# A change to a kernel

A Trainium2 kernel in Tile. Each change is traced through the code before it is run; then its result is given, and at the end why.

## The inputs

From the reference program:

~~~python
D_MODEL = 1024
BATCH = 1
SEQ = 1024
DEPTH = 2
N_MIXERS = 2
GRID_W = 64
EPS = 1e-6
ATT_HEADS = 8
ATT_KV_HEADS = 2
ATT_HEAD_DIM = 128
ATT_GROUP = ATT_HEADS // ATT_KV_HEADS
ATT_Q_BLOCK = 128
ROPE_THETA = 10000.0
ATT_Q_W = ATT_HEADS * ATT_HEAD_DIM
ATT_KV_W = ATT_KV_HEADS * ATT_HEAD_DIM
ATT_IN_W = 2 * ATT_Q_W + 2 * ATT_KV_W
GDN_QK_HEADS = 8
GDN_V_HEADS = 16
GDN_DK = 128
GDN_DV = 128
GDN_CONV = 5
GDN_CHUNK = 64
GDN_QK_W = GDN_QK_HEADS * GDN_DK
GDN_V_W = GDN_V_HEADS * GDN_DV
GDN_CONV_W = 2 * GDN_QK_W + GDN_V_W
GDN_IN_W = GDN_CONV_W + GDN_V_W + 4 * GDN_V_HEADS
D_FF = 2816
FFN_CONV = 3
kernel_name = "hybrid_axial_gqa_gated_deltanet_convffn_encoder"
_drawn_inputs = setup_inputs
def setup_inputs(seed: int = 0) -> dict:
    key = jax.random.key(seed)
    ks = jax.random.split(key, 24)
    n_attn = (DEPTH + N_MIXERS - 1) // N_MIXERS
    n_gdn = DEPTH // N_MIXERS
    f32 = jnp.float32
    def w(k, shape, fan_in):
        return jax.random.normal(k, shape, f32) * (fan_in ** -0.5)
    def gain(k, shape):
        return 1.0 + 0.02 * jax.random.normal(k, shape, f32)
    a_log = jnp.log(jax.random.uniform(ks[12], (n_gdn, 2, GDN_V_HEADS), f32, 1.0, 16.0))
    dt = jnp.exp(jax.random.uniform(ks[13], (n_gdn, 2, GDN_V_HEADS), f32,
                                    float(np.log(1e-3)), float(np.log(1e-1))))
    dt_bias = dt + jnp.log(-jnp.expm1(-dt))
    return {
        "x": jax.random.normal(ks[0], (BATCH, SEQ, D_MODEL), f32),
        "norm_mix": gain(ks[1], (DEPTH, D_MODEL)),
        "norm_ffn": gain(ks[2], (DEPTH, D_MODEL)),
        "norm_final": gain(ks[3], (D_MODEL,)),
        "attn_w_in": w(ks[4], (n_attn, D_MODEL, ATT_IN_W), D_MODEL),
        "attn_q_norm": gain(ks[5], (n_attn, ATT_HEAD_DIM)),
        "attn_k_norm": gain(ks[6], (n_attn, ATT_HEAD_DIM)),
        "attn_w_out": w(ks[7], (n_attn, ATT_Q_W, D_MODEL), ATT_Q_W),
        "gdn_w_in": w(ks[8], (n_gdn, D_MODEL, GDN_IN_W), D_MODEL),
        "gdn_conv_w": w(ks[9], (n_gdn, GDN_CONV, GDN_CONV_W), GDN_CONV),
        "gdn_conv_b": 0.02 * jax.random.normal(ks[10], (n_gdn, GDN_CONV_W), f32),
        "gdn_a_log": a_log,
        "gdn_dt_bias": dt_bias,
        "gdn_o_norm": gain(ks[14], (n_gdn, GDN_DV)),
        "gdn_w_out": w(ks[15], (n_gdn, GDN_V_W, D_MODEL), GDN_V_W),
        "ffn_w_up": w(ks[16], (DEPTH, D_MODEL, 2 * D_FF), D_MODEL),
        "ffn_conv_w": w(ks[17], (DEPTH, FFN_CONV, 2 * D_FF), FFN_CONV),
        "ffn_conv_b": 0.02 * jax.random.normal(ks[18], (DEPTH, 2 * D_FF), f32),
        "ffn_w_down": w(ks[19], (DEPTH, D_FF, D_MODEL), D_FF),
    }
def setup_inputs(seed=0):
    import zlib
    import numpy as np
    out = dict(_drawn_inputs(seed))
    spreads = {}
    factors = {'norm_mix': 3.372,
     'norm_final': 9.017,
     'attn_q_norm': 8.0,
     'attn_k_norm': 8.0,
     'gdn_conv_b': 3.17,
     'gdn_o_norm': 16.215,
     'norm_ffn': 4.991,
     'ffn_conv_b': 5.049}
    for name, (base, spread) in spreads.items():
        noise = np.random.default_rng([zlib.crc32(name.encode()), seed]).standard_normal(out[name].shape)
        drawn = base * np.exp(spread * noise) if base else spread * noise
        out[name] = __import__('jax').numpy.asarray(drawn.astype(out[name].dtype))
    for name, factor in factors.items():
        out[name] = (out[name] * factor).astype(out[name].dtype)
    return out
~~~

## The kernel

This version passes the check below. Parts that the changes do not touch are left out, as marked.

~~~python
# ... lines 1 to 4 stand in the diff
from concourse import mybir
from concourse.bass_utils import run_bass_kernel_spmd
F32 = mybir.dt.float32
F32R = mybir.dt.float32r
F16 = mybir.dt.float16
AF = mybir.ActivationFunctionType
ALU = mybir.AluOpType
AX = mybir.AxisListType
PSUM = bass.MemoryType.PSUM
DRAM = bass.MemoryType.DRAM
P = 128
S = 1024
D = 1024
KT = D // P
NC = S // P
NH = 8
EPS = 1e-6
NFF = 22
FF_GROUPS = (6, 6, 6, 4)
H2 = S // 2
HALVES = (slice(0, H2), slice(H2, S))
Q32 = [slice(32 * i, 32 * i + 32) for i in range(4)]
def flat(t):
    return t.rearrange("p a b -> p (a b)")
class Trunk:
    def __init__(self, ctx, tc, ap):
        self.tc, self.nc, self.ap = tc, tc.nc, ap
        nc = self.nc
        pool = lambda **k: ctx.enter_context(tc.tile_pool(**k))
# ... lines 34 to 40 stand in the diff
        self.power = self.const.tile([P, 16], F32, name="power")
        nc.vector.memset(self.power, -0.5)
        self.gain_mix = self.load("norm_mix", [P, 2, KT])
        self.gain_ffn = self.load("norm_ffn", [P, 2, KT])
        self.gain_final = self.load("norm_final", [P, KT])
    def load(self, name, shape, pool=None, src=None, bufs=None):
        t = (pool or self.const).tile(list(shape), F32, name=name, bufs=bufs)
        self.nc.sync.dma_start(out=t, in_=self.ap[name] if src is None else src)
        return t
    def big(self):
# ... lines 51 to 56 stand in the diff
            setattr(self, n, ctx.enter_context(self.tc.tile_pool(name=n, bufs=b, space=PSUM)))
        return ctx
    def spill(self, name, src, shape=(P, S)):
        t = self.dram.tile(list(shape), F32, name=name)
        self.nc.sync.dma_start(out=t, in_=src)
        return t
    def split(self, src, hi, lo):
        self.nc.scalar.copy(out=hi, in_=src)
        self.nc.vector.tensor_tensor(out=lo, in0=src, in1=hi.bitcast(F32), op=ALU.subtract)
    def weights(self, src):
        kt, n = src.shape[1], src.shape[2]
        step = H2 // n
        out = []
        for k in range(0, kt, step):
            c = min(step, kt - k)
            raw = self.wp.tile([P, H2], F32, name="w_raw", bufs=2)[:, :c * n]
            hi = self.wp.tile([P, H2], F32R, name="w_hi")[:, :c * n]
            lo = self.wp.tile([P, H2], F32R, name="w_lo")[:, :c * n]
            self.nc.sync.dma_start(out=raw, in_=src[:, k:k + c].rearrange("p k n -> p (k n)"))
            self.split(raw, hi, lo)
            out += [(hi[:, i * n:(i + 1) * n], lo[:, i * n:(i + 1) * n]) for i in range(c)]
        return out
    def dense(self, acc, w, ys, halves=HALVES):
        n = len(ys)
        one = len(halves) == 1
        for k, ((hi, lo), (yh, yl)) in enumerate(zip(w, ys)):
            for t, (a, y) in enumerate(((hi, yh), (hi, yl), (lo, yh))):
                for hs in halves:
                    self.nc.tensor.matmul(acc if one else acc[:, hs], lhsT=a, rhs=y[:, hs],
                                          start=(k == 0 and t == 0), stop=(k == n - 1 and t == 2))
    def pair(self, pool, tag="y", w=S):
        return (pool.tile([P, w], F32R, name=tag + "h"), pool.tile([P, w], F32R, name=tag + "l"))
    def rstd(self, tot, n, pool, tag="rs"):
        nc = self.nc
        w = tot.shape[-1]
        v, r = (pool.tile([P, w], F32, name=f"{tag}{i}_{w}", bufs=2) for i in range(2))
        nc.vector.tensor_scalar(out=v, in0=tot, scalar1=1.0 / n, scalar2=EPS, op0=ALU.mult, op1=ALU.add)
        nc.gpsimd.tensor_tensor(out=r, in0=v, in1=self.power[:, :w], op=ALU.pow)
        return r
    def lane_sums(self, acc, sq):
        for j in range(sq.shape[-1] // P):
            self.nc.tensor.matmul(acc[:, j:j + 1], lhsT=sq[:, j * P:(j + 1) * P], rhs=self.ones[:, 0:1],
                                  start=True, stop=True)
    def spread(self, r):
        bc = self.bank()
# ... lines 102 to 105 left out
    def norm(self, h, gain, tmp, ys=None, out=None):
        nc = self.nc
        for i, hs in enumerate(HALVES):
            ssq = None
            for k in range(KT):
                sq = tmp.tile([P, H2], F32, name="sq", bufs=3)
# ... lines 112 to 115 left out
            tot = self.bank()
            self.lane_sums(tot, ssq)
            bc = self.spread(self.rstd(tot[:, 0:H2 // P], D, tmp))
            for k in range(KT):
                y = tmp.tile([P, H2], F32, name="sq", bufs=3)
# ... lines 121 to 130 left out
        nc.scalar.copy(out=raw, in_=acc)
# ... lines 132 to 138 left out
    def attention(self):
        nc, tc, ap = self.nc, self.tc, self.ap
        w = ap["attn_in"]
        with ExitStack() as ctx, ExitStack() as kvs, self.banks(sp=4):
            kv = kvs.enter_context(tc.tile_pool(name="kv", bufs=1, side="right"))
            op = ctx.enter_context(tc.tile_pool(name="op", bufs=1))
            tmp = ctx.enter_context(tc.tile_pool(name="tmp", bufs=5))
            o = [op.tile([P, S], F32, name=f"o{h}") for h in range(NH)]
            gains = self.load("attn_gain", [P, 4], kv)
            ks = []
            vh = kv.tile([P, NC, 256], F32R, name="vh")
            vl = kv.tile([P, NC, 256], F32R, name="vl")
            scale = kv.tile([P, NH, NC], F32, name="scale")
            qd, gd = [], []
            with tc.tile_pool(name="yp", bufs=KT) as yp, tc.tile_pool(name="rp", bufs=1) as rp:
                for hs in HALVES:
                    for k in range(KT):
                        nc.sync.dma_start(out=o[k][:, hs], in_=ap["xT"][k][:, hs])
                self.cos = self.load("cos", [P, S], rp)
                self.sin = self.load("sin", [P, S], rp)
                ys = [self.pair(yp) for _ in range(KT)]
                self.norm(o, self.gain_mix[:, 0], tmp, ys)
                for j in range(2):
                    acc = self.big()
                    self.dense(acc, self.weights(w[NH + j]), ys)
                    sq = tmp.tile([P, S], F32, name="t")
                    r = self.rope(acc, gains[:, 2:3], gains[:, 3:4], sq, tmp)
                    kp = self.pair(kv, f"k{j}")
                    tot = self.bank()
                    self.lane_sums(tot, sq)
                    rk = self.rstd(tot[:, :NC], P, tmp)
                    for i, hs in enumerate(HALVES):
                        bc = self.spread(rk[:, 4 * i:4 * i + 4])
                        nc.vector.tensor_tensor(out=r[:, hs], in0=r[:, hs], in1=bc, op=ALU.mult)
                    self.split(r, *kp)
                    ks.append(kp)
                wv = self.weights(ap["attn_v"])
                for i in range(0, NC, 2):
                    acc = self.bank()
                    for t in range(2):
                        tok = slice((i + t) * P, (i + t + 1) * P)
                        for k, ((hi, lo), (yh, yl)) in enumerate(zip(wv, ys)):
                            for n, (a, b) in enumerate(((yh, hi), (yl, hi), (yh, lo))):
                                nc.tensor.matmul(acc[:, t * 256:(t + 1) * 256], lhsT=a[:, tok], rhs=b,
                                                 start=(k == 0 and n == 0), stop=(k == KT - 1 and n == 2))
# ... lines 184 to 190 left out
                for h in range(NH):
                    acc = self.big()
                    self.dense(acc, self.weights(w[h]), ys)
                    sq = tmp.tile([P, S], F32, name="t")
                    r = self.rope(acc, gains[:, 0:1], gains[:, 1:2], sq, tmp)
                    tot = self.bank()
# ... lines 197 to 200 left out
            with tc.tile_pool(name="qp", bufs=2) as qp, tc.tile_pool(name="pt", bufs=4) as ptp:
# ... lines 202 to 204 left out
            with tc.tile_pool(name="yp", bufs=KT) as yp:
                ys = [self.pair(yp) for _ in range(KT)]
# ... lines 207 to 211 left out
        for hs in HALVES:
# ... lines 213 to 215 left out
                r = tmp.tile([P, H2], F32, name="res", bufs=2)
                self.nc.sync.dma_start(out=r, in_=res(m)[:, hs])
                self.nc.vector.tensor_tensor(out=self.h[m][:, hs], in0=acc, in1=r, op=ALU.add)
    def heads(self, qd, gd, ks, vh, vl, scale, o, tmp, qp, ptp):
# ... lines 220 to 249 left out
        for g, (h, hs) in enumerate(groups):
# ... lines 251 to 256 left out
            for j in range(NC):
# ... lines 258 to 260 left out
                for i in range(4):
                    nc.tensor.transpose(out=pt[:, i * P:(i + 1) * P], in_=ps[g][i][:, j * P:(j + 1) * P],
                                        identity=self.ident)
# ... lines 264 to 269 left out
    def ffn_layer(self, layer):
        nc, tc, ap = self.nc, self.tc, self.ap
        with tc.tile_pool(name="yp", bufs=KT) as yp, tc.tile_pool(name="gp", bufs=6) as gp, \
                tc.tile_pool(name="tmp", bufs=5) as tmp, self.banks(sp=4):
            cw = self.load("ffn_cw", [P, 2 * NFF, 4], tmp, ap["ffn_cw"][layer], bufs=1)
            ys = [self.pair(yp) for _ in range(KT)]
            self.norm(self.h, self.gain_ffn[:, layer], tmp, ys)
            f0 = 0
            for gi, n in enumerate(FF_GROUPS):
# ... lines 279 to 302 left out
                else:
                    for hs in HALVES:
                        for m in range(KT):
                            acc = self.bank()
                            self.dense(acc, self.weights(w(m)), g, [hs])
                            nc.vector.tensor_tensor(out=self.h[m][:, hs], in0=acc, in1=self.h[m][:, hs], op=ALU.add)
                f0 += n
# ... lines 310 to 335 stand in the diff
            nc.scalar.activation(out=t[0], in_=t[0], func=AF.Exp, scale=-1.0)
            nc.vector.tensor_scalar(out=t[1], in0=t[0], scalar1=1.0, scalar2=None, op0=ALU.add)
            nc.scalar.activation(out=t[2], in_=t[1], func=AF.Ln)
            nc.vector.tensor_scalar(out=t[3], in0=t[1], scalar1=-1.0, scalar2=None, op0=ALU.add)
            nc.vector.tensor_tensor(out=t[0], in0=t[0], in1=t[3], op=ALU.subtract)
            nc.vector.reciprocal(out=t[1], in_=t[1])
            nc.vector.tensor_tensor(out=t[0], in0=t[0], in1=t[1], op=ALU.mult)
            nc.vector.tensor_tensor(out=t[0], in0=t[0], in1=t[2], op=ALU.add)
            sp = gt.tile([P, 2, 2, P], F32, name="sp")
            nc.vector.scalar_tensor_tensor(out=sp.rearrange("p a d m -> p (a d m)"), in0=xf, scalar=0.0, in1=t[0],
# ... lines 346 to 355 stand in the diff
                nc.tensor.matmul(tot[:, d * P:(d + 1) * P], lhsT=self.ones, rhs=g[:, d], start=True, stop=True)
            gc = gt.tile([P, 2, P], F32, name="gc")
            nc.vector.tensor_copy(out=flat(gc), in_=cum[:, :2 * P])
            self.egc, self.negc, self.ebias, self.egl, self.yds = (
                gp.tile([P, 2, P], F32, name=n) for n in ("egc", "negc", "ebias", "egl", "yds"))
# ... lines 361 to 364 left out
            nc.scalar.activation(out=flat(self.egl), in_=tot[:, :2 * P], func=AF.Exp)
            nc.vector.tensor_tensor(out=t[0][:, :2 * P], in0=tot[:, :2 * P], in1=flat(self.ebias), op=ALU.add)
            nc.scalar.activation(out=flat(self.yds), in_=t[0][:, :2 * P], func=AF.Exp)
            rows = self.bank()
            for d in range(2):
# ... lines 370 to 378 stand in the diff
        nc.scalar.activation(out=t, in_=acc, func=AF.Identity, scale=c[:, 2:3], bias=c[:, 5:6])
        for i, sh in ((0, -2), (1, -1), (3, 1), (4, 2)):
            o, a = (t[:, -sh:], acc[:, :S + sh]) if sh < 0 else (t[:, :S - sh], acc[:, sh:])
            nc.vector.scalar_tensor_tensor(out=o, in0=a, scalar=c[:, i:i + 1], in1=o, op0=ALU.mult, op1=ALU.add)
        nc.scalar.activation(out=t, in_=t, func=AF.Silu)
        return t
    def gdn_in(self, j, ys, tmp, dp):
        nc = self.nc
        w, cw = self.ap["gdn_in"], self.cw5
        pk = self.dram.tile([NC, P, 5, P], F32, name=f"pk{j}")
        self.pk.append(pk)
        def proj(i):
            acc = self.big()
            self.dense(acc, self.weights(w[i]), ys)
            return acc
# ... lines 394 to 444 stand in the diff
        return kks, qks
    def gate_rows(self, i, acc, tmp):
        z = tmp.tile([P, S], F32, name="t")
        self.nc.scalar.activation(out=z, in_=acc, func=AF.Silu)
# ... lines 449 to 481 stand in the diff
        self.negoff = self.load("negoff", [P, P], dp)
        self.lvl = self.load("lvl", [P, 2, 3, 32], dp)
        self.cw5 = self.load("gdn_cw", [P, 32, 6], dp)
        self.o_gain = self.load("gdn_gain", [P, 1], dp)
        half = {}
        for n, w in (("mask4", P), ("id32", 32), ("ident", P)):
            t = self.load(n, [P, w], dp) if n != "ident" else self.ident
# ... lines 489 to 499 stand in the diff
        every = lambda t: t.unsqueeze(1).broadcast_to([P, 16, t.shape[-1]])
        mms = lambda acc, l, r: [nc.tensor.matmul(acc[:, m], lhsT=l[:, m], rhs=r[:, m], start=True, stop=True)
                                 for m in range(16)]
        def plus(acc, l, r, base):
            for m in range(16):
# ... lines 505 to 524 stand in the diff
            acc = packed()
            plus(acc, bx, tp, id_all)
            tp = small("tp")
            nc.scalar.copy(out=flat(tp), in_=flat(acc))
        for lv in range(3):
# ... lines 530 to 539 left out
            tp = small("tp")
            nc.scalar.copy(out=flat(tp), in_=flat(acc))
        wk = dp.tile([P, 16, 32], F16, name="wk", bufs=1)
        nc.vector.transpose(out=flat(wk), in_=flat(tp))
        for q in Q32:
# ... lines 545 to 555 stand in the diff
        x64 = dp.tile([P, 16, 64], F16, name="x64", bufs=1)
        for h in range(2):
            ms = range(8 * h, 8 * h + 8)
# ... lines 559 to 565 stand in the diff
                nc.tensor.matmul(acc[b, m % 8], lhsT=w0[b, m, b], rhs=x64[b, m], start=True, stop=True)
# ... lines 567 to 668 stand in the diff
            yp = yps.enter_context(tc.tile_pool(name="yp", bufs=KT))
            ys = [self.pair(yp) for _ in range(KT)]
            xd = [self.spill(f"xd{k}", self.h[k]) for k in range(KT)]
            with tc.tile_pool(name="nt", bufs=1) as nt:
                self.norm(self.h, self.gain_mix[:, 1], nt, ys)
            self.hp.close()
            gp = right.enter_context(tc.tile_pool(name="gp", bufs=1, side="right"))
            self.gates(ys, gp)
# ... lines 677 to 697 stand in the diff
                for m in range(KT):
                    acc = self.big()
                    self.dense(acc, self.weights(ap["gdn_out"][m][:, k0:k1]), os)
                    r = tmp.tile([P, S], F32, name="t")
                    nc.sync.dma_start(out=r, in_=xd[m])
# ... lines 703 to 709 left out
            with tc.tile_pool(name="ot", bufs=2) as ot, self.banks(sp=4):
# ... lines 711 to 723 left out
    def run(self, out, start, stop):
# ... lines 725 to 732 left out
        if stop == 5:
            with tc.tile_pool(name="ft", bufs=1) as ft, self.banks(sp=4):
# ... lines 735 to 766 left out
    a["gdn_in"] = tiles(w[:, :48 * P], KT)
# ... lines 768 to 784 left out
    row, col = r[:, None] % 32, np.arange(32)[None, :]
# ... lines 786 to 797 left out
    col = np.tile(np.arange(64), 16).astype(f)
# ... lines 799 to 817 left out
~~~

## The check

Each version is built for the chip and then run in the instruction-level simulator with its race detector on. The run must end, and the outputs must be finite and agree with the reference within bounds. A version can fail by a data race, a semaphore race, a deadlock, NaN or inf, wrong values, a read of memory that it has not written, or a refusal by the build. The simulator fills memory that was never written with NaN and refuses most reads of bytes that still belong to an earlier tile. Tile gives a tile its slot at its first write; tiles of one tag take their slots in the order in which the code first writes them, while other ready work may be reordered; a deadlock over slots is found when the kernel is built.

## Change 1, to the kernel above

~~~diff
--- before.py
+++ after.py
@@ -1,4 +1,4 @@
-from contextlib import ExitStack
+from contextlib import ExitStack, contextmanager
 import numpy as np
 import concourse.bass as bass
 import concourse.tile as tile
@@ -34,7 +34,7 @@
         self.const = pool(name="const", bufs=1)
         self.dram = pool(name="dram", bufs=1, space=DRAM)
         self.mm = pool(name="mm", bufs=2, space=PSUM)
-        self.wp = pool(name="wp", bufs=4)
+        self.wp = pool(name="wp", bufs=3)
         self.ones = self.const.tile([P, P], F32, name="ones")
         nc.vector.memset(self.ones, 1.0)
         self.ident = self.load("ident", [P, P])
@@ -51,6 +51,13 @@
         return self.mm.tile([P, S], F32, name="mm")
     def bank(self):
         return self.sp.tile([P, H2], F32, name="sp")
+    @contextmanager
+    def ahead(self, n):
+        tc = self.tc
+        p = tc.cur_priority
+        q = tc.cur_priority = p - n * 100000
+        yield
+        tc.cur_priority = p + tc.cur_priority - q
     def banks(self, **bufs):
         ctx = ExitStack()
         for n, b in bufs.items():
@@ -310,26 +317,26 @@
     def gates(self, ys, gp):
         nc, tc, ap = self.nc, self.tc, self.ap
         with tc.tile_pool(name="gt", bufs=1) as gt:
+            rows = gt.tile([64, S], F32, name="rows")
+            acc = self.big()[:64]
+            self.dense(acc, self.weights(ap["gdn_ab"]), ys)
+            nc.scalar.copy(out=rows, in_=acc)
             acc = self.bank()
-            wab = self.weights(ap["gdn_ab"])
             for n in range(NC):
-                tok = slice(n * P, (n + 1) * P)
-                for k, ((hi, lo), (yh, yl)) in enumerate(zip(wab, ys)):
-                    for t, (a, b) in enumerate(((yh, hi), (yl, hi), (yh, lo))):
-                        nc.tensor.matmul(acc[:, n * 64:(n + 1) * 64], lhsT=a[:, tok], rhs=b,
-                                         start=(k == 0 and t == 0), stop=(k == KT - 1 and t == 2))
-            ab = acc.rearrange("p (n d a h) -> p n d a h", n=NC, d=2, a=2)
+                nc.tensor.transpose(out=acc[:, n * 64:(n + 1) * 64], in_=rows[:, n * P:(n + 1) * P],
+                                    identity=self.ident[:64, :64])
+            ab = acc.rearrange("p (n d a j v) -> p d a j n v", n=NC, d=2, a=2, v=2)
+            heads = lambda t: t.rearrange("p (j n v) -> p j n v", j=8, n=NC)
+            every = lambda t: t.rearrange("p (j v) -> p j v", v=2).unsqueeze(2).broadcast_to([P, 8, NC, 2])
             dtb = self.load("dtb", [P, 2, 16], gt, ap["gdn_dt"].partition_broadcast(P))
             alog = self.load("alog", [P, 2, 16], gt, ap["gdn_alog"].partition_broadcast(P))
             tri = self.load("tri", [P, 2, P], gt)
             nc.scalar.activation(out=alog, in_=alog, func=AF.Exp)
+            nc.vector.tensor_scalar(out=flat(alog), in0=flat(alog), scalar1=-1.0, scalar2=None, op0=ALU.mult)
             x = gt.tile([P, 2, 2, P], F32, name="x")
             for d in range(2):
-                xa = x[:, 0, d].rearrange("p (n h) -> p n h", n=NC)
-                xb = x[:, 1, d].rearrange("p (n h) -> p n h", n=NC)
-                nc.vector.tensor_tensor(out=xa, in0=ab[:, :, d, 0], op=ALU.add,
-                                        in1=dtb[:, d].unsqueeze(1).broadcast_to([P, NC, 16]))
-                nc.vector.tensor_scalar(out=xb, in0=ab[:, :, d, 1], scalar1=-1.0, scalar2=None, op0=ALU.mult)
+                nc.vector.tensor_tensor(out=heads(x[:, 0, d]), in0=ab[:, d, 0], in1=every(dtb[:, d]), op=ALU.add)
+                nc.vector.tensor_scalar(out=heads(x[:, 1, d]), in0=ab[:, d, 1], scalar1=-1.0, scalar2=None, op0=ALU.mult)
             xf = x.rearrange("p a d m -> p (a d m)")
             t = [gt.tile([P, 512], F32, name=f"sp{i}") for i in range(4)]
             nc.vector.scalar_tensor_tensor(out=t[0], in0=xf, scalar=-1.0, in1=xf, op0=ALU.mult, op1=ALU.max)
@@ -346,10 +353,7 @@
                                            op0=ALU.max, op1=ALU.add)
             g = gt.tile([P, 2, P], F32, name="g")
             for d in range(2):
-                nc.vector.scalar_tensor_tensor(
-                    out=g[:, d].rearrange("p (n h) -> p n h", n=NC), scalar=-1.0, op0=ALU.mult, op1=ALU.mult,
-                    in0=sp[:, 0, d].rearrange("p (n h) -> p n h", n=NC),
-                    in1=alog[:, d].unsqueeze(1).broadcast_to([P, NC, 16]))
+                nc.vector.tensor_tensor(out=heads(g[:, d]), in0=heads(sp[:, 0, d]), in1=every(alog[:, d]), op=ALU.mult)
             cum, tot = self.bank(), self.bank()
             for d in range(2):
                 nc.tensor.matmul(cum[:, d * P:(d + 1) * P], lhsT=tri[:, d], rhs=g[:, d], start=True, stop=True)
@@ -370,9 +374,9 @@
                 nc.tensor.transpose(out=rows[:, d * P:(d + 1) * P], in_=gc[:, d], identity=self.ident)
             rs = gt.tile([P, 2, P], F32, name="rs")
             nc.scalar.copy(out=flat(rs), in_=rows[:, :2 * P])
-            self.grow = self.dram.tile([2, 16, NC, P], F32, name="grow")
+            self.grow = self.dram.tile([2, P, P], F32, name="grow")
             for d in range(2):
-                nc.sync.dma_start(out=self.grow[d].rearrange("h n c -> n h c"), in_=rs[:, d])
+                nc.sync.dma_start(out=self.grow[d], in_=rs[:, d])
     def conv5(self, acc, c, tmp):
         nc = self.nc
         t = tmp.tile([P, S], F32, name="t")
@@ -394,51 +398,55 @@
         def put(i, t):
             nc.sync.dma_start(out=pk[:, :, i].rearrange("n p c -> p n c"), in_=t.rearrange("p (n c) -> p n c", n=NC))
         def natural(t, i):
-            pt = self.big()
-            for n in range(NC):
-                nc.tensor.transpose(out=pt[:, n * P:(n + 1) * P], in_=t[:, n * P:(n + 1) * P], identity=self.ident)
-            r = tmp.tile([P, S], F32, name="t")
-            nc.scalar.copy(out=r, in_=pt)
-            put(i, r)
-        kq = []
-        tot = self.bank()
-        for i, c in enumerate((8 + j, j)):
-            t = self.conv5(proj(c), cw[:, c], tmp)
-            sq = tmp.tile([P, S], F32, name="t")
-            nc.scalar.activation(out=sq, in_=t, func=AF.Square)
-            self.lane_sums(tot[:, i * NC:(i + 1) * NC], sq)
-            kq.append(t)
+            for h in range(2):
+                pt = self.bank()
+                for n in range(4):
+                    nc.tensor.transpose(out=pt[:, n * P:(n + 1) * P], in_=t[:, h * H2 + n * P:h * H2 + (n + 1) * P],
+                                        identity=self.ident)
+                r = tmp.tile([P, H2], F32, name="h", bufs=2)
+                nc.scalar.copy(out=r, in_=pt)
+                nc.sync.dma_start(out=pk[4 * h:4 * h + 4, :, i].rearrange("n p c -> p n c"),
+                                  in_=r.rearrange("p (n c) -> p n c", n=4))
+        kq = [self.conv5(proj(c), cw[:, c], tmp) for c in (8 + j, j)]
+        with self.ahead(4):
+            tot = self.bank()
+            for i in range(2):
+                for h, hs in enumerate(HALVES):
+                    sq = tmp.tile([P, H2], F32, name="h", bufs=2)
+                    nc.scalar.activation(out=sq, in_=kq[i][:, hs], func=AF.Square)
+                    self.lane_sums(tot[:, i * NC + 4 * h:i * NC + 4 * h + 4], sq)
+            r = self.rstd(tot[:, :2 * NC], 1, dp)
+            self.rq.append(dp.tile([P, NC, 2], F32, name="rq", bufs=2))
+            nc.vector.tensor_scalar(out=self.rq[j], in0=r[:, NC:].unsqueeze(2).broadcast_to([P, NC, 2]),
+                                    scalar1=float(P) ** -0.5, scalar2=None, op0=ALU.mult)
+            kT, qT = kq
+            rd = self.dram.tile([NC, P], F32, name=f"rd{j}")
+            nc.sync.dma_start(out=rd.rearrange("n p -> p n"), in_=r[:, :NC])
+            for h, hs in enumerate(HALVES):
+                bc = tmp.tile([P, H2], F32, name="h", bufs=2)
+                nc.sync.dma_start(out=bc.rearrange("p (n c) -> p n c", n=4),
+                                  in_=rd[4 * h:4 * h + 4].partition_broadcast(P))
+                nc.vector.tensor_tensor(out=kT[:, hs], in0=kT[:, hs], in1=bc, op=ALU.mult)
+            put(0, kT)
+            put(1, qT)
+            kks, qks = {}, {}
+            for i in (1, 0):
+                kks[i], qks[i] = (dp.tile([P, H2], F32, name=n, bufs=3) for n in ("kks", "qks"))
+                for rhs, dst in ((kT, kks[i]), (qT, qks[i])):
+                    acc = self.bank()
+                    for n in range(4):
+                        tok = slice((4 * i + n) * P, (4 * i + n + 1) * P)
+                        nc.tensor.matmul(acc[:, n * P:(n + 1) * P], lhsT=kT[:, tok], rhs=rhs[:, tok], start=True, stop=True)
+                    if rhs is kT:
+                        chunks = lambda t: t.rearrange("p (n c) -> p n c", n=4)
+                        nc.vector.tensor_tensor(out=chunks(dst), in0=chunks(acc), op=ALU.mult,
+                                                in1=self.negoff.unsqueeze(1).broadcast_to([P, 4, P]))
+                    else:
+                        nc.scalar.copy(out=dst, in_=acc)
         z = lambda e: self.gate_rows(2 * j + e, proj(32 + 2 * j + e), tmp)
         z(0)
-        r = self.rstd(tot[:, :2 * NC], 1, dp)
-        nc.vector.tensor_scalar(out=r[:, NC:], in0=r[:, NC:], scalar1=float(P) ** -0.5, scalar2=None, op0=ALU.mult)
-        pt = self.bank()
-        nc.tensor.transpose(out=pt[:2 * NC, :P], in_=r, identity=self.ident)
-        rr = dp.tile([2 * NC, P], F32, name="rr", bufs=1)
-        nc.vector.tensor_copy(out=rr, in_=pt[:2 * NC, :P])
-        rd = self.spill(f"rd{j}", rr, (2 * NC, P))
-        for i, t in enumerate(kq):
-            bc = tmp.tile([P, S], F32, name="t")
-            nc.sync.dma_start(out=bc.rearrange("p (n c) -> p n c", n=NC),
-                              in_=rd[i * NC:(i + 1) * NC].partition_broadcast(P))
-            nc.vector.tensor_tensor(out=t, in0=t, in1=bc, op=ALU.mult)
-            put(i, t)
-        kT, qT = kq
-        kks = dp.tile([P, S], F32, name="kks", bufs=1)
-        qks = dp.tile([P, S], F32, name="qks", bufs=1)
-        for rhs, dst in ((kT, kks), (qT, qks)):
-            acc = self.big()
-            for n in range(NC):
-                tok = slice(n * P, (n + 1) * P)
-                nc.tensor.matmul(acc[:, tok], lhsT=kT[:, tok], rhs=rhs[:, tok], start=True, stop=True)
-            if dst is kks:
-                nc.vector.tensor_tensor(out=kks.rearrange("p (n c) -> p n c", n=NC), op=ALU.mult,
-                                        in0=acc.rearrange("p (n c) -> p n c", n=NC),
-                                        in1=self.negoff.unsqueeze(1).broadcast_to([P, NC, P]))
-            else:
-                nc.scalar.copy(out=qks, in_=acc)
+        z(1)
         natural(kT, 2)
-        z(1)
         for e in range(2):
             i = 16 + 2 * j + e
             natural(self.conv5(proj(i), cw[:, i], tmp), 3 + e)
@@ -449,33 +457,30 @@
         self.zd[i] = self.spill(f"zd{i}", z)
     def decay(self, j, d, kks, qks, dp):
         nc = self.nc
-        ah = dp.tile([P, 16, P], F16, name="ah", bufs=1)
-        al = dp.tile([P, 16, P], F16, name="al", bufs=1)
-        prs = []
-        for hf in range(2):
-            pr = dp.tile([P, 8, P], F32, name="pr", bufs=3)
+        ah, al, prs = {}, {}, {}
+        for i in (range(4) if d == 0 else range(3, -1, -1)):
+            if i // 2 not in ah:
+                ah[i // 2], al[i // 2] = (dp.tile([P, 8, P], F16, name=n, bufs=3) for n in ("ah", "al"))
+            pr = prs[i] = dp.tile([P, 4, P], F32, name="pr", bufs=6)
+            m0 = 16 * j + 4 * i
+            nc.sync.dma_start(out=pr, in_=self.grow[d, m0:m0 + 4].partition_broadcast(P))
+            for m in range(4):
+                nc.vector.scalar_tensor_tensor(out=pr[:, m], in0=pr[:, m], in1=self.maskneg[:, d],
+                                               scalar=self.ebias[:, d, m0 + m:m0 + m + 1], op0=ALU.add, op1=ALU.add)
+            nc.scalar.activation(out=pr, in_=pr, func=AF.Exp)
             prn = pr.rearrange("p (n v) c -> p n v c", v=2)
-            for v in range(2):
-                nc.sync.dma_start(out=prn[:, :, v], in_=self.grow[d, 2 * j + v, 4 * hf:4 * hf + 4].partition_broadcast(P))
-            for n in range(4):
-                for v in range(2):
-                    m = (4 * hf + n) * 16 + 2 * j + v
-                    nc.vector.scalar_tensor_tensor(out=prn[:, n, v], in0=prn[:, n, v], in1=self.maskneg[:, d],
-                                                   scalar=self.ebias[:, d, m:m + 1], op0=ALU.add, op1=ALU.add)
-            nc.scalar.activation(out=flat(pr), in_=flat(pr), func=AF.Exp)
-            bc = lambda t: (t[:, hf * H2:(hf + 1) * H2].rearrange("p (n c) -> p n c", n=4).unsqueeze(2)
-                            .broadcast_to([P, 4, 2, P]))
-            at = dp.tile([P, 8, P], F32, name="at", bufs=1)
+            bc = lambda t: (t[i // 2][:, (i % 2) * 256:(i % 2) * 256 + 256].rearrange("p (n c) -> p n c", n=2)
+                            .unsqueeze(2).broadcast_to([P, 2, 2, P]))
+            at = dp.tile([P, 4, P], F32, name="at", bufs=1)
             nc.vector.tensor_tensor(out=at.rearrange("p (n v) c -> p n v c", v=2), in0=prn, in1=bc(kks), op=ALU.mult)
             nc.vector.tensor_tensor(out=prn, in0=prn, in1=bc(qks), op=ALU.mult)
-            hs = slice(8 * hf, 8 * hf + 8)
-            nc.scalar.copy(out=ah[:, hs], in_=at)
-            nc.vector.tensor_tensor(out=al[:, hs], in0=at, in1=ah[:, hs], op=ALU.subtract)
-            prs.append(pr)
+            hi, lo = (t[i // 2][:, 4 * (i % 2):4 * (i % 2) + 4] for t in (ah, al))
+            nc.scalar.copy(out=hi, in_=at)
+            nc.vector.tensor_tensor(out=lo, in0=at, in1=hi, op=ALU.subtract)
         return ah, al, prs
     def delta_buffers(self, dp):
         nc = self.nc
-        self.zb = {n: dp.tile([P, 16, P], F16, name=n, bufs=1) for n in ("ax", "bx", "ap", "t0", "w0")}
+        self.zb = {n: dp.tile([P, 16, P], F16, name=n, bufs=1) for n in ("ax", "bx", "t0", "w0")}
         for n in self.zb:
             nc.vector.memset(self.zb[n], 0.0)
         self.maskneg = self.load("maskneg", [P, 2, P], dp)
@@ -489,11 +494,12 @@
             half[n] = dp.tile([P, w], F16, name=n + "_16", bufs=1)
             nc.vector.tensor_copy(out=half[n], in_=t)
         self.mask4, self.id32, self.ident16 = half["mask4"], half["id32"], half["ident"]
-        self.nident16 = dp.tile([P, P], F16, name="nident16", bufs=1)
-        nc.vector.tensor_scalar(out=self.nident16, in0=self.ident, scalar1=-1.0, scalar2=None, op0=ALU.mult)
+        self.nident16, self.twice16 = (dp.tile([P, P], F16, name=n, bufs=1) for n in ("nident16", "twice16"))
+        for t, f in ((self.nident16, -1.0), (self.twice16, 2.0)):
+            nc.vector.tensor_scalar(out=t, in0=self.ident, scalar1=f, scalar2=None, op0=ALU.mult)
     def inverse(self, d, ah, al, dp):
         nc = self.nc
-        ax, bx, apb, t0, w0 = (self.zb[n] for n in ("ax", "bx", "ap", "t0", "w0"))
+        ax, bx, t0, w0 = (self.zb[n] for n in ("ax", "bx", "t0", "w0"))
         up = [(Q32[i], Q32[i + 1]) for i in (0, 2)]
         dn = [(Q32[i + 1], Q32[i]) for i in (0, 2)]
         a, b = (slice(0, 64), slice(64, 128)) if d == 0 else (slice(64, 128), slice(0, 64))
@@ -505,20 +511,18 @@
                 nc.tensor.matmul(acc[:, m], lhsT=l[:, m], rhs=r[:, m], start=(m == 0), stop=False)
             nc.tensor.matmul(flat(acc), lhsT=self.ident16, rhs=base, start=False, stop=True)
         packed = lambda: self.ip.tile([P, 16, 32], F32, name="ip")
-        small = lambda n: dp.tile([P, 16, 32], F16, name=n, bufs=2)
-        for r, c in (dn if d == 0 else up):
-            nc.gpsimd.memset(apb[r, :, c], 0.0)
+        small = lambda n: dp.tile([P, 16, 32], F16, name=n, bufs=2 if n == "tp" else 1)
         for r, c in (up if d == 0 else dn):
             nc.gpsimd.memset(t0[r, :, c], 0.0)
         for r, c in (dn if d == 0 else up) + (up if d == 0 else dn):
             nc.gpsimd.memset(w0[r, :, c], 0.0)
         nc.gpsimd.memset(t0[a, :, b], 0.0)
         nc.gpsimd.memset(w0[b, :, a], 0.0)
-        for q in Q32:
-            nc.vector.tensor_copy(out=ax[q, :, q], in_=ah[q, :, q])
-        for s, c in (up if d == 0 else dn):
-            nc.vector.tensor_copy(out=apb[s, :, c], in_=ah[s, :, c])
-        nc.vector.tensor_tensor(out=bx, in0=ah, in1=every(self.mask4), op=ALU.mult)
+        for h in ah:
+            hs = slice(8 * h, 8 * h + 8)
+            for q in Q32:
+                nc.vector.tensor_copy(out=ax[q, hs, q], in_=ah[h][q, :, q])
+            nc.vector.tensor_tensor(out=bx[:, hs], in0=ah[h], in1=every(self.mask4)[:, hs], op=ALU.mult)
         id_all = every(self.id32)
         tp = id_all
         for k in range(3):
@@ -545,11 +549,16 @@
             nc.vector.tensor_copy(out=w0[q, :, q], in_=wk[q])
             nc.vector.tensor_copy(out=t0[q, :, q], in_=tp[q])
         acc = packed()
-        mms(acc, apb, tp)
         x = small("x")
-        nc.scalar.copy(out=flat(x), in_=flat(acc))
+        for c, r in (dn if d == 0 else up):
+            for m in range(16):
+                nc.tensor.matmul(acc[c, m], lhsT=ah[m // 8][r, m % 8, c], rhs=tp[r, m], start=True, stop=True)
+        for c, r in (dn if d == 0 else up):
+            nc.scalar.copy(out=x[c], in_=acc[c])
         acc = packed()
-        mms(acc, w0, x)
+        for c, r in (dn if d == 0 else up):
+            for m in range(16):
+                nc.tensor.matmul(acc[c, m], lhsT=w0[c, m, c], rhs=x[c, m], start=True, stop=True)
         for r, c in (dn if d == 0 else up):
             nc.scalar.copy(out=t0[r, :, c], in_=acc[r])
             nc.vector.transpose(out=w0[c, :, r], in_=t0[r, :, c])
@@ -559,7 +568,7 @@
             hs = slice(8 * h, 8 * h + 8)
             acc = self.ip.tile([P, 8, 64], F32, name="ip")
             for m in ms:
-                nc.tensor.matmul(acc[b, m % 8], lhsT=ah[a, m, b], rhs=t0[a, m, a], start=True, stop=True)
+                nc.tensor.matmul(acc[b, m % 8], lhsT=ah[h][a, m % 8, b], rhs=t0[a, m, a], start=True, stop=True)
             nc.scalar.copy(out=x64[b, hs], in_=acc[b])
             acc = self.ip.tile([P, 8, 64], F32, name="ip")
             for m in ms:
@@ -567,102 +576,110 @@
                 nc.tensor.matmul(acc[a, m % 8], lhsT=x64[b, m], rhs=w0[b, m, b], start=True, stop=True)
             nc.scalar.copy(out=t0[b, hs, a], in_=acc[b])
             nc.scalar.copy(out=w0[a, hs, b], in_=acc[a])
-        ws = [dp.tile([P, 8, P], F32, name="w", bufs=3) for _ in range(2)]
+        ws = {}
         for h in (range(4) if d == 0 else range(3, -1, -1)):
             ms = range(4 * h, 4 * h + 4)
             hs = slice(4 * h, 4 * h + 4)
             acc = self.ip.tile([P, 4, P], F32, name="ip")
             for m in ms:
-                nc.tensor.matmul(acc[:, m % 4], lhsT=ah[:, m], rhs=t0[:, m], start=(m % 4 == 0), stop=False)
-                nc.tensor.matmul(acc[:, m % 4], lhsT=al[:, m], rhs=t0[:, m], start=False, stop=False)
-            nc.tensor.matmul(flat(acc), lhsT=self.nident16, rhs=flat(t0[:, hs]), start=False, stop=False)
-            nc.tensor.matmul(flat(acc), lhsT=self.ident16, start=False, stop=True,
-                             rhs=self.ident16.unsqueeze(1).broadcast_to([P, 4, P]))
+                nc.tensor.matmul(acc[:, m % 4], lhsT=ah[h // 2][:, m % 8], rhs=t0[:, m], start=(m % 4 == 0), stop=False)
+                nc.tensor.matmul(acc[:, m % 4], lhsT=al[h // 2][:, m % 8], rhs=t0[:, m], start=False, stop=False)
+            nc.tensor.matmul(flat(acc), lhsT=self.nident16, rhs=flat(t0[:, hs]), start=False, stop=True)
             r = dp.tile([P, 4, P], F16, name="r", bufs=2)
             nc.scalar.copy(out=r, in_=acc)
             acc = self.ip.tile([P, 4, P], F32, name="ip")
             for m in ms:
                 nc.tensor.matmul(acc[:, m % 4], lhsT=r[:, m % 4], rhs=w0[:, m], start=(m % 4 == 0), stop=False)
-            nc.tensor.matmul(flat(acc), lhsT=self.ident16, rhs=flat(w0[:, hs]), start=False, stop=True)
-            nc.scalar.copy(out=ws[h // 2][:, 4 * (h % 2):4 * (h % 2) + 4], in_=acc)
+            nc.tensor.matmul(flat(acc), lhsT=self.twice16, rhs=flat(w0[:, hs]), start=False, stop=True)
+            ws[h] = dp.tile([P, 4, P], F32, name="w", bufs=6)
+            nc.scalar.copy(out=ws[h], in_=acc)
         return ws
     def chain(self, j, d, ws, prs, o, dp):
         nc = self.nc
-        st = dp.tile([P, 2, P], F32, name="st", bufs=2)
-        sf = flat(st)
+        st = dp.tile([P, 2, P], F32, name="st", bufs=1)
+        sd = dp.tile([P, 2, P], F32, name="sd", bufs=1)
         for t in range(NC):
             n = t if d == 0 else NC - 1 - t
-            hf, i = n // 4, 2 * (n % 4)
-            w, pr = ws[hf], prs[hf]
-            col = lambda tile_, e: tile_[:, d, n * 16 + 2 * j + e: n * 16 + 2 * j + e + 1]
+            q, i, m = n // 2, 2 * (n % 2), 16 * j + 2 * n
+            on = o[n // 4][:, n % 4]
+            w, pr = ws[q], prs[q]
+            col = lambda tile_, e: tile_[:, d, m + e: m + e + 1]
             c = dp.tile([P, 5, P], F32, name="c", bufs=2)
             nc.sync.dma_start(out=c, in_=self.pk[j][n])
             kT, qT, kn, v = c[:, 0], c[:, 1], c[:, 2], c[:, 3:5]
+            if t < NC - 1:
+                kd = dp.tile([P, 2, P], F32, name="kd", bufs=1)
+                for e in range(2):
+                    nc.gpsimd.tensor_scalar(out=kd[:, e], in0=kn, scalar1=col(self.yds, e), scalar2=1.0,
+                                            op0=ALU.mult, op1=ALU.mult)
+                    if t:
+                        nc.gpsimd.tensor_scalar(out=sd[:, e], in0=st[:, e], scalar1=col(self.egl, e), scalar2=1.0,
+                                                op0=ALU.mult, op1=ALU.mult)
             if t:
                 a = self.cp.tile([P, 2, 2, P], F32, name="cp")
-                nc.tensor.matmul(a[:, 0], lhsT=kT, rhs=sf, start=True, stop=True)
-                nc.tensor.matmul(a[:, 1], lhsT=qT, rhs=sf, start=True, stop=True)
-                r = dp.tile([P, 2, P], F32, name="r0", bufs=2)
+                nc.tensor.matmul(a[:, 0], lhsT=kT, rhs=flat(st), start=True, stop=True)
+                nc.tensor.matmul(a[:, 1], lhsT=qT, rhs=flat(st), start=True, stop=True)
+                r = dp.tile([P, 2, P], F32, name="r0", bufs=1)
                 for e in range(2):
                     nc.vector.scalar_tensor_tensor(out=r[:, e], in0=a[:, 0, e], scalar=col(self.negc, e), in1=v[:, e],
                                                    op0=ALU.mult, op1=ALU.add)
                 for e in range(2):
                     if d == 0:
-                        nc.scalar.activation(out=o[:, n, e], in_=a[:, 1, e], func=AF.Identity, scale=col(self.egc, e))
+                        nc.scalar.activation(out=on[:, e], in_=a[:, 1, e], func=AF.Identity, scale=col(self.egc, e))
                     else:
-                        nc.vector.scalar_tensor_tensor(out=o[:, n, e], in0=a[:, 1, e], scalar=col(self.egc, e),
-                                                       in1=o[:, n, e], op0=ALU.mult, op1=ALU.add)
+                        nc.vector.scalar_tensor_tensor(out=on[:, e], in0=a[:, 1, e], scalar=col(self.egc, e),
+                                                       in1=on[:, e], op0=ALU.mult, op1=ALU.add)
             else:
                 r = v
             b = self.cp.tile([P, 2, 2, P], F32, name="cp")
             for e in range(2):
                 nc.tensor.matmul(b[:, 0, e], lhsT=w[:, i + e], rhs=r[:, e], start=True, stop=True)
-            y = dp.tile([P, 2, P], F32, name="y", bufs=2)
+            y = dp.tile([P, 2, P], F32, name="y", bufs=1)
             nc.scalar.copy(out=y, in_=b[:, 0])
             if t < NC - 1:
-                yd = dp.tile([P, 2, P], F32, name="yd", bufs=2)
+                cc = self.cp.tile([P, 2, P], F32, name="cp")
                 for e in range(2):
-                    nc.vector.tensor_scalar(out=yd[:, e], in0=b[:, 0, e], scalar1=col(self.yds, e), scalar2=None,
-                                            op0=ALU.mult)
-                cc = self.cp.tile([P, 2, P], F32, name="cp")
-                nc.tensor.matmul(cc, lhsT=kn, rhs=yd, start=True, stop=True)
+                    nc.tensor.matmul(cc[:, e], lhsT=kd[:, e], rhs=y[:, e], start=True, stop=True)
                 if t == 0:
                     nc.scalar.copy(out=st, in_=cc)
                 else:
-                    for e in range(2):
-                        nc.vector.scalar_tensor_tensor(out=st[:, e], in0=st[:, e], scalar=col(self.egl, e),
-                                                       in1=cc[:, e], op0=ALU.mult, op1=ALU.add)
+                    nc.vector.tensor_tensor(out=st, in0=cc, in1=sd, op=ALU.add)
             for e in range(2):
                 nc.tensor.matmul(b[:, 1, e], lhsT=pr[:, i + e], rhs=y[:, e], start=True, stop=True)
             if t == 0 and d == 0:
-                nc.scalar.copy(out=o[:, n], in_=b[:, 1])
+                nc.scalar.copy(out=on, in_=b[:, 1])
             else:
-                nc.vector.tensor_tensor(out=o[:, n], in0=b[:, 1], in1=o[:, n], op=ALU.add)
+                nc.vector.tensor_tensor(out=on, in0=b[:, 1], in1=on, op=ALU.add)
     def head_out(self, j, o, dp):
         nc = self.nc
-        of = o.rearrange("p n e c -> p (n e) c")
-        ss = dp.tile([P, 16], F32, name="ss", bufs=1)
-        for h in range(4):
-            sq = dp.tile([P, 4, P], F32, name="ho", bufs=1)
-            hs = slice(4 * h, 4 * h + 4)
-            nc.scalar.activation(out=sq, in_=of[:, hs], func=AF.Square)
-            nc.vector.tensor_reduce(out=ss[:, hs], in_=sq, op=ALU.add, axis=AX.X)
-        rs = self.rstd(ss, P, dp, tag="ro")
-        nc.vector.tensor_tensor(out=of, in0=of, in1=rs.unsqueeze(2).broadcast_to([P, 16, P]), op=ALU.mult)
-        for e in range(2):
-            od = self.dram.tile([P, S], F32, name=f"od{2 * j + e}")
-            for i, hs in enumerate(HALVES):
-                z = dp.tile([P, H2], F32, name="ho", bufs=1)
+        od = [self.dram.tile([P, S], F32, name=f"od{2 * j + e}") for e in range(2)]
+        for i in (1, 0):
+            hs = HALVES[i]
+            ss = dp.tile([P, 8], F32, name="ss", bufs=1)
+            of = o[i].rearrange("p n e c -> p (n e) c")
+            for m in range(8):
+                sq = dp.tile([P, P], F32, name="sq", bufs=1)
+                nc.scalar.activation(out=sq, in_=of[:, m], func=AF.Square, accum_out=ss[:, m:m + 1])
+            rq = self.rq[j][:, 4 * i:4 * i + 4].rearrange("p n e -> p (n e)")
+            for _ in range(2):
+                nc.vector.tensor_tensor(out=ss, in0=ss, in1=rq, op=ALU.mult)
+            rs = self.rstd(ss, P, dp, tag="ro")
+            nc.vector.tensor_tensor(out=rs, in0=rs, in1=rq, op=ALU.mult)
+            for m in range(8):
+                nc.gpsimd.tensor_scalar(out=of[:, m], in0=of[:, m], scalar1=rs[:, m:m + 1], scalar2=1.0,
+                                        op0=ALU.mult, op1=ALU.mult)
+            for e in range(2):
+                z = dp.tile([P, H2], F32, name="z", bufs=1)
                 nc.sync.dma_start(out=z, in_=self.zd[2 * j + e][:, hs])
-                pt = self.cp.tile([P, H2], F32, name="cp")
+                pt = self.bank()
                 for n in range(4):
-                    nc.tensor.transpose(out=pt[:, n * P:(n + 1) * P], in_=o[:, 4 * i + n, e], identity=self.ident)
+                    nc.tensor.transpose(out=pt[:, n * P:(n + 1) * P], in_=o[i][:, n, e], identity=self.ident)
                 nc.vector.scalar_tensor_tensor(out=z, in0=pt, scalar=self.o_gain, in1=z, op0=ALU.mult, op1=ALU.mult)
-                nc.sync.dma_start(out=od[:, hs], in_=z)
-            self.od.append(od)
+                nc.sync.dma_start(out=od[e][:, hs], in_=z)
+        self.od += od
     def gdn(self):
         nc, tc, ap = self.nc, self.tc, self.ap
-        self.pk, self.zd, self.od = [], {}, []
+        self.pk, self.rq, self.zd, self.od = [], [], {}, []
         with ExitStack() as left, ExitStack() as right:
             nb = left.enter_context(self.banks(sp=4))
             yps = left.enter_context(ExitStack())
@@ -677,21 +694,24 @@
             nb.close()
             nb = left.enter_context(self.banks(sp=1, ip=1, cp=2))
             dp = right.enter_context(tc.tile_pool(name="dp", bufs=1, side="right"))
-            tmp = right.enter_context(tc.tile_pool(name="tmp", bufs=4, side="right"))
+            tmp = right.enter_context(tc.tile_pool(name="tmp", bufs=3, side="right"))
             self.delta_buffers(dp)
-            grams = self.gdn_in(0, ys, tmp, dp)
+            grams = {0: self.gdn_in(0, ys, tmp, dp)}
             for j in range(8):
-                o = dp.tile([P, NC, 2, P], F32, name="o", bufs=1)
-                for d in range(2):
-                    ah, al, prs = self.decay(j, d, *grams, dp)
-                    ws = self.inverse(d, ah, al, dp)
-                    self.chain(j, d, ws, prs, o, dp)
-                self.head_out(j, o, dp)
                 if j < 7:
-                    grams = self.gdn_in(j + 1, ys, tmp, dp)
+                    grams[j + 1] = self.gdn_in(j + 1, ys, tmp, dp)
                 if j == 6:
                     yps.close()
                     oy = left.enter_context(tc.tile_pool(name="oy", bufs=KT))
+                o = [dp.tile([P, 4, 2, P], F32, name="o", bufs=3) for _ in range(2)]
+                for d in range(2):
+                    with self.ahead(4):
+                        ah, al, prs = self.decay(j, d, *grams[j], dp)
+                        ws = self.inverse(d, ah, al, dp)
+                    with self.ahead(2):
+                        self.chain(j, d, ws, prs, o, dp)
+                with self.ahead(2):
+                    self.head_out(j, o, dp)
             for i, (k0, k1) in enumerate(((0, 8), (8, 14))):
                 os = self.split_rows(self.od[k0:k1], oy, tmp)
                 nxt = []
~~~

### Trace

1. The hunks in order.
- Import of `contextmanager`.
- Pool `wp` goes from bufs 4 to 3, so tags `w_hi` and `w_lo` have three slots each; `w_raw` keeps its own bufs=2.
- `ahead` alters `tc.cur_priority`.
- `gates` does one dense product into `big()[:64]`, then eight transposes, and uses column order j, n, v. `grow` becomes [2, P, P].
- `gdn_in` works in halves, with tags `h` (2), `rq` (2), `kks`/`qks` (3) and DRAM `rd`.
- `decay` works in quarters, with `pr` (6) and `ah`/`al` (3).
- `inverse` drops `ap`, adds `twice16`, gives `x` one buffer, and multiplies by quadrant; `w` has 6 slots.
- `chain` adds `kd`, `sd` and per-e state products. `head_out` works by halves.
- `gdn` starts projection j+1 before delta j; `tmp` goes from 4 to 3.

2. The `wp` pool. Its only user in the print is `weights`: `step = H2 // n`, one `w_hi` and one `w_lo` tile per chunk, all chunks made before any product. For the common operand, n=128 and kt=8: step is 512 // 128 = 4, so there are 2 chunks. A group of 6 also gives 2 chunks. `gdn_ab` has n=64 and kt=8: step 8, one chunk. Three slots hold any of these, and `dense` finishes with them before the next call needs them all.

3. Which call needs more than three chunks? In `attention`, `wv = self.weights(ap["attn_v"])` feeds `rhs=b` into `acc[:, t * 256:(t + 1) * 256]`. The output is 256 columns wide, so n=256 and step is 512 // 256 = 2. The loop closes its sum with `stop=(k == KT - 1 and n == 2)` over `zip(wv, ys)`, so there are 8 entries. The chunks are k = 0, 2, 4, 6: four `w_hi` tiles and four `w_lo` tiles, against three slots.

4. Can the first chunk leave before the fourth is written? Earlier users are the two k projections, whose tiles retire when their matmuls end. Then chunks 0, 1 and 2 of `wv` take slots 0, 1 and 2. Chunk 3 (k=6,7) is first written by `self.split(raw, hi, lo)` and needs a slot back. Chunk 0 is read for k=0,1 in every trip: i=0 t=0, i=0 t=1, i=2, i=4, and last i=6 t=1. A release depends on all accessors of the tile, so it waits for the matmuls of i=6, t=1. Chunks 1 and 2 have the same last trip.

5. Could reordering let those reads go first? Trip i=0, t=0 runs k=0 to 5 on chunks 0 to 2, then k=6 needs chunk 3. There are four `sp` banks under `self.banks(sp=4)`, so the accumulators of i=2, 4 and 6 might start early at t=0. But within one accumulator, t=1 writes the same bank: 2 × 256 fp32 values are 2 KiB. Its first matmul has start=True. The Trainium skill's PSUM page says such a matmul clears the written bits of the whole bank in the quadrants written, so t=1 may not begin while t=0 is open; TensorE instructions on one bank keep queue order. Hence i=6 t=1 k=0 follows i=6 t=0 k=7, which needs chunk 3. Chunk 3 needs chunk 0, 1 or 2 released; each of those needs i=6 t=1; that needs chunk 3. The cycle is closed. With four slots the passing code held all four chunks at once, which agrees with the count.

6. Does any changed line break the cycle? No hunk touches the v projection or the `bufs` of `w_hi` and `w_lo`, whose `tile` calls name none and so take the pool's 3. `ahead` is used only in the delta layer.

7. `gates`. `ab` splits 512 columns into n=8, d=2, a=2, j=8, v=2. `heads` orders j, n, v, so m = 16j + 2n + v. `chain` uses `m = 16 * j + 2 * n` and `decay` uses `m0 = 16 * j + 4 * i` for n = 2i and 2i+1. The transposed gc has rows m, and `grow[d]` stores them so. The -1 folded into `alog` replaces the old scalar -1. The indices agree.

8. Slots of `kks` under the new order. Projection 0 writes halves 1 and 0, projection 1 takes the third slot for its half 1, and its half 0 waits for `decay(0, 1)`, which reads half 1 at i=3, 2. Does that decay need anything stuck behind it? `pr` gives it two slots at once and more after `chain(0, 0)`; `ah` gives one, then `inverse(0, 0)` frees another. The stalled half holds the single `sp` bank, but decay, inverse and chain use `ip` and `cp`. This empties. For `o`, j=1 takes the third slot and then one freed by `head_out(0)`, earlier in the code.

9. `inverse`. The residual lost its added identity: r is now A·T − T in place of I + A·T − T. Does the result agree? Then w = rᵀ·w0 plus 2·w0 where it was plus w0; the missing identity contributes exactly one w0. The algebra holds. The first set of quadrant products, with `ah` as lhsT, writes Q1 from row tile Q0 and Q3 from row tile Q2 (d=0) into one bank. The measured collisions are per bank and quadrant, while a vendor sentence forbids different row tiles in one bank at the same time; this stays a second, uncertain risk of a bank conflict.

10. `x` is written and read only on the quadrants `c`, so no unwritten bytes enter there. In `chain`, `sd` is written when t>0 and read only in the `else` of `t == 0`; `kd` is written for t < NC−1, the same condition as its reader.

11. Weighing. The three-slot `w_hi`/`w_lo` cycle is certain on every schedule and lies in the attention layer, and a slot cycle is found when the kernel is built. The row-tile question in step 9 could arise only in a run, and only possibly. The forecast is a deadlock over the `wp` slots at the v projection.

Verdict before the run: it deadlocks (chance of passing: 4 in 100).

### Result

The version deadlocked.

~~~text
DeadlockException: Deadlock detected!
Tile res_4665 (needed by I-4666, InstDMACopy from kernel.py::224) is waiting for a slot of tag 'res' (without tag= or offset=, a tile's tag is its name) of pool 'tmp' (bufs=2); all of that tag's slots are held by res_4585, res_4625.
Tile w_hi_506 (needed by I-509, InstTensorCopy from kernel.py::71) is waiting for a slot of tag 'w_hi' (without tag= or offset=, a tile's tag is its name) of pool 'wp' (bufs=3); all of that tag's slots are held by w_hi_488, w_hi_494, w_hi_500.
Tile w_raw_722 (needed by I-725, InstDMACopy from kernel.py::82) is waiting for a slot of tag 'w_raw' (without tag= or offset=, a tile's tag is its name) of pool 'wp' (bufs=2); all of that tag's slots are held by w_raw_505, w_raw_716.
If the tiles on a line above must be live at the same time, raise bufs= for their tag or give some of them another tag.
  line 834, in kernel: build(nc, arrs)
  line 828, in build: with tile.TileContext(nc) as tc, ExitStack() as ctx:
~~~

## Trying a fix

Steps 3 to 5 found it. `w_hi_506` is chunk 3 of `wv`; `w_hi_488`, `w_hi_494` and `w_hi_500` are chunks 0 to 2, filling bufs=3. `w_raw_505` feeds chunk 3, so `w_raw_722` queues; `res_4665` likely waits downstream. Only this call lacks a fourth slot, so `rp` can supply it.

~~~diff
--- before.py
+++ after.py
@@ -71,5 +71,5 @@
         self.nc.scalar.copy(out=hi, in_=src)
         self.nc.vector.tensor_tensor(out=lo, in0=src, in1=hi.bitcast(F32), op=ALU.subtract)
-    def weights(self, src):
+    def weights(self, src, pool=None):
         kt, n = src.shape[1], src.shape[2]
         step = H2 // n
@@ -78,6 +78,6 @@
             c = min(step, kt - k)
             raw = self.wp.tile([P, H2], F32, name="w_raw", bufs=2)[:, :c * n]
-            hi = self.wp.tile([P, H2], F32R, name="w_hi")[:, :c * n]
-            lo = self.wp.tile([P, H2], F32R, name="w_lo")[:, :c * n]
+            hi = (pool or self.wp).tile([P, H2], F32R, name="w_hi")[:, :c * n]
+            lo = (pool or self.wp).tile([P, H2], F32R, name="w_lo")[:, :c * n]
             self.nc.sync.dma_start(out=raw, in_=src[:, k:k + c].rearrange("p k n -> p (k n)"))
             self.split(raw, hi, lo)
@@ -180,5 +180,5 @@
                     self.split(r, *kp)
                     ks.append(kp)
-                wv = self.weights(ap["attn_v"])
+                wv = self.weights(ap["attn_v"][:, :6]) + self.weights(ap["attn_v"][:, 6:], rp)
                 for i in range(0, NC, 2):
                     acc = self.bank()
~~~

The first six entries fill three `wp` slots; the last two live in `rp`, so all eight coexist and the cycle opens. `rp` gains 4 KiB per partition exactly where `wp` lost 4 KiB, so attention's total returns to the passing one, while the delta layer keeps the smaller `wp`. Left-out feed-forward lines may hold two weight lists at once, and the delta layer's slots, space and quadrant products have not yet been run. A pass is somewhat more likely than not. Chance of passing: 66 in 100.

The patched version passed the check.

The pass confirms that six entries in three `wp` slots and two in `rp` open the cycle, and that no second fault follows in the simulator; the patched version was not run on a chip. The patch cures the fault, keeps `wp` at three and gives up no printed part of the change. "Only this call lacks a fourth slot" reached past the printed lines, since some calls of `weights` are left out; the pass found no other.

## Why change 1 failed

Tiles of one tag that are live at the same time need as many slots as there are of them; the message states this rule, and the release of a tile after its last reader makes it bind here. Before change 1 the pool had bufs=4, exactly the number of chunks that the value product keeps live, so these lines were safe with nothing to spare.

On a chip. The build stops while the instructions are being ordered, so no program exists and nothing reaches a chip.

The trace in hindsight. Steps 3 to 5 decided it, and they hold: 8 entries at 2 a chunk are 4 chunks against 3 slots.

Step 3 took n=256 from the output slice, since the packing of `attn_v` is left out; the message and the pass bear it out. The first run also settles whether reordering could free a chunk in this build: it did not.

Step 9 named a second risk, quadrant products from different row tiles into one bank. The patched version leaves those lines alone and passes, which does not settle that risk for a chip. The slot order of `kks` and `o` in step 8 is also unchanged in the patched version, and its build and run found no deadlock there.

To carry over. When a change lowers a pool's `bufs`, count for every caller how many tiles of each tag must be live at once, including the caller with the widest operand in a layer that the rest of the change does not touch.
